# A change to a kernel

A Trainium2 kernel in raw Bass. Each change is traced through the code before it is run; then its result is given, and at the end why.

## The inputs

From the reference program:

~~~python
D_MODEL = 1024
BATCH = 1
SEQ = 1024
DEPTH = 1
DEC_BATCH = 1
DEC_SEQ = 256
PAST_LEN = 128
CHUNK = 128
A_WIDTH = 1024
A_GROUPS = 8
A_GROUP_DIM = A_WIDTH // A_GROUPS
N_HEADS = 8
QK_NOPE_DIM = 128
QK_ROPE_DIM = 64
QK_HEAD_DIM = QK_NOPE_DIM + QK_ROPE_DIM
V_HEAD_DIM = 128
Q_LORA_RANK = 256
KV_LORA_RANK = 128
ROPE_THETA = 10000.0
Q_BLOCK = 128
N_EXPERTS = 16
EXPERT_FF = 1024
CAPACITY_FACTOR = 2
NORM_EPS = 1e-6
OFF_UV = 0
OFF_CQ = OFF_UV + 2 * A_WIDTH
OFF_CKV = OFF_CQ + Q_LORA_RANK
OFF_KR = OFF_CKV + KV_LORA_RANK
OFF_GA = OFF_KR + QK_ROPE_DIM
OFF_GB = OFF_GA + D_MODEL
IN_COLS = OFF_GB + D_MODEL
kernel_name = "hybrid_gmlp_mla_ec_encoder"
_drawn_inputs = setup_inputs
def setup_inputs(seed: int = 0) -> dict:
    key = jax.random.key(seed)
    ks = jax.random.split(key, 24)
    def nrm(k, shape, fan_in):
        return jax.random.normal(k, shape, jnp.float32) * (fan_in ** -0.5)
    def gain(k, shape):
        return 1.0 + 0.02 * jax.random.normal(k, shape, jnp.float32)
    L = DEPTH
    return {
        "x_prompt": jax.random.normal(ks[0], (BATCH, SEQ, D_MODEL), jnp.float32),
        "x_sample": jax.random.normal(ks[1], (DEC_BATCH, DEC_SEQ, D_MODEL), jnp.float32),
        "norm1_g": gain(ks[2], (L, D_MODEL)),
        "w_in": nrm(ks[3], (L, D_MODEL, IN_COLS), D_MODEL),
        "v_norm_g": gain(ks[4], (L, A_WIDTH)),
        "w_spatial": nrm(ks[5], (L, A_GROUPS, CHUNK, CHUNK), CHUNK),
        "b_spatial": gain(ks[6], (L, A_GROUPS, CHUNK)),
        "w_a_out": nrm(ks[7], (L, A_WIDTH, D_MODEL), A_WIDTH),
        "q_norm_g": gain(ks[8], (L, Q_LORA_RANK)),
        "w_uq": nrm(ks[9], (L, Q_LORA_RANK, N_HEADS * QK_HEAD_DIM), Q_LORA_RANK),
        "kv_norm_g": gain(ks[10], (L, KV_LORA_RANK)),
        "w_ukv": nrm(ks[11], (L, KV_LORA_RANK, N_HEADS * (QK_NOPE_DIM + V_HEAD_DIM)), KV_LORA_RANK),
        "q_head_g": gain(ks[12], (L, QK_HEAD_DIM)),
        "k_head_g": gain(ks[13], (L, QK_HEAD_DIM)),
        "w_b_out": nrm(ks[14], (L, N_HEADS * V_HEAD_DIM, D_MODEL), N_HEADS * V_HEAD_DIM),
        "w_out": nrm(ks[15], (L, D_MODEL, D_MODEL), D_MODEL),
        "norm2_g": gain(ks[16], (L, D_MODEL)),
        "w_router": nrm(ks[17], (L, D_MODEL, N_EXPERTS), D_MODEL),
        "w_gate": nrm(ks[18], (L, N_EXPERTS, D_MODEL, EXPERT_FF), D_MODEL),
        "w_up": nrm(ks[19], (L, N_EXPERTS, D_MODEL, EXPERT_FF), D_MODEL),
        "w_down": nrm(ks[20], (L, N_EXPERTS, EXPERT_FF, D_MODEL), EXPERT_FF),
    }
def setup_inputs(seed=0):
    import zlib
    import numpy as np
    out = dict(_drawn_inputs(seed))
    spreads = {}
    factors = {'norm1_g': 2.998,
     'v_norm_g': 5.293,
     'b_spatial': 5.695,
     'q_norm_g': 8.0,
     'kv_norm_g': 8.0,
     'q_head_g': 8.0,
     'k_head_g': 8.0,
     'norm2_g': 3.229}
    for name, (base, spread) in spreads.items():
        noise = np.random.default_rng([zlib.crc32(name.encode()), seed]).standard_normal(out[name].shape)
        drawn = base * np.exp(spread * noise) if base else spread * noise
        out[name] = __import__('jax').numpy.asarray(drawn.astype(out[name].dtype))
    for name, factor in factors.items():
        out[name] = (out[name] * factor).astype(out[name].dtype)
    return out
~~~

## The kernel

This version passes the check below. Parts that the changes do not touch are left out, as marked.

~~~python
from contextlib import ExitStack
import concourse.bass as bass
from concourse import mybir
F32 = mybir.dt.float32
F32R = mybir.dt.float32r
U32 = mybir.dt.uint32
ALU = mybir.AluOpType
ACT = mybir.ActivationFunctionType
AX_X = mybir.AxisListType.X
P = 128
D = 1024
KD = D // P
TP, TS = 1024, 256
T = TP + TS
NCH = T // P
NCH_P = TP // P
BLOCKS = [(0, 512), (512, 512), (1024, 256)]
BANK = 512
H = 8
NOPE, ROPE = 128, 64
HEAD = NOPE + ROPE
QR, KVR = 256, 128
# ... lines 23 to 27 left out
E = 16
# ... lines 29 to 34 left out
def build(nc, x_p, x_s, norm1_g, w_in, v_norm_g, w_spatial, b_spatial, w_a_out, q_norm_g, w_uq,
# ... lines 36 to 38 left out
    with ctx:
        def sem(name):
            return ctx.enter_context(nc.semaphore(name))
        def sb(stack, name, shape, dt=F32):
            return stack.enter_context(nc.sbuf_tensor(name, shape, dt))
        def f32(ap):
            return ap.bitcast(F32)
# ... lines 46 to 53 left out
        def bank(b, n=BANK, w=1):
            return PS[:, b * BANK:b * BANK + n * w]
        def lin_set(j, b):
            o = 3 * BANK * j + BLOCKS[b][0]
            return PS[:, o:o + BLOCKS[b][1]]
        def lin_all(j):
            return PS[:, 3 * BANK * j:3 * BANK * j + T]
        ident = sb(ctx, "ident", [P, P])
        ones = sb(ctx, "ones", [P, P])
# ... lines 63 to 66 left out
        gq = small[:, 11:12]
        gqr = small[:, 12:13]
        gk = small[:, 13:14]
# ... lines 70 to 78 left out
        rq_v = small[:, 96:106]
        rq_s = small[:, 106:116]
        rq_r = small[:, 116:126]
        rq = small[:, 126:136]
        mx = small[:, 136:146]
        nmx = small[:, 146:156]
        psumr = small[:, 156:166]
        prec = small[:, 166:176]
# ... lines 87 to 92 left out
        epsc = small[:, 209:210]
        rk_v = small[:, 210:220]
        rk_s = small[:, 220:230]
        rk_r = small[:, 230:240]
        spare = small[:, 240:241]
# ... lines 98 to 103 left out
        with ExitStack() as s:
# ... lines 105 to 110 left out
            with ExitStack() as s2:
                tab_q = sb(s2, "tab_q", [P, T])
                cq_hi = sb(s2, "cq_hi", [P, 2, T], F32R)
                cq_lo = sb(s2, "cq_lo", [P, 2, T], F32R)
                ckv = sb(s2, "ckv", [P, T])
                krf = sb(s2, "krf", [P, T])
                sq_kr = sb(s2, "sq_kr", [P, T])
                ckv_hi = sb(s2, "ckv_hi", [P, T], F32R)
                ckv_lo = sb(s2, "ckv_lo", [P, T], F32R)
# ... lines 120 to 131 left out
                with ExitStack() as s3:
# ... lines 133 to 135 left out
                    akv_raw = sb(s3, "akv_raw", [P, 256])
                    ak_hi = sb(s3, "ak_hi", [P, P], F32R)
                    ak_lo = sb(s3, "ak_lo", [P, P], F32R)
                    kf = sb(s3, "kf", [P, T])
                    diag = sb(s3, "diag", [P, T])
                    prob = sb(s3, "prob", [P, 2, TP])
# ... lines 142 to 178 left out
        with ExitStack() as s:
            q_hi = sb(s, "q_hi", [P, T], F32R)
            q_lo = sb(s, "q_lo", [P, T], F32R)
            qr2 = sb(s, "qr2", [P, T], F32R)
            k_hi = sb(s, "k_hi", [P, T], F32R)
            k_lo = sb(s, "k_lo", [P, T], F32R)
            kr2 = sb(s, "kr2", [P, T], F32R)
            krl = sb(s, "krl", [P, T], F32R)
            v_hi = sb(s, "v_hi", [P, T], F32R)
            v_lo = sb(s, "v_lo", [P, T], F32R)
            pt_hi = sb(s, "pt_hi", [P, NCH_P, BANK], F32R)
            pt_lo = sb(s, "pt_lo", [P, NCH_P, BANK], F32R)
# ... lines 191 to 196 left out
        ut = gt[:, 0, :]
        sq_q, sq_qr, sq_k = stg[:, 0, :], gt[:, 0, :], gt[:, 1, :]
        rt1, rt2 = stg[0:ROPE, 1, :], prob[:, :, :].rearrange("p a n -> p (a n)")[0:ROPE, 0:T]
        rt3 = diag[0:ROPE, :]
        names = """consts params n1_ssq n1_small n1_xn n1_tr n1_h n1_hi n1_lo
            w_in0 w_in1 w_hi_s w_lo_s blk evac stored0 stored1 v_sq v_acc
# ... lines 203 to 210 stand in the diff
           ix_g ix_s gath tx_pe txs_pe xh_act xl_dve xs_dve silu_p silu_s mul_p mul_s th_pe ths_pe hh_act
# ... lines 212 to 218 stand in the diff
            return n + credit.get(name, 0)
        w_in_s = [S["w_in0"], S["w_in1"]]
        stored = [S["stored0"], S["stored1"]]
        x_in_s = [sem(f"x_loaded{n}") for n in range(5)]
        ld_in = [S["ld_in0"], S["ld_in1"]]
        gt_in = [S["gt_in0"], S["gt_in1"]]
        def mm3(pe, out, lh, ll, rh, rl, first, last):
            pe.matmul(out, lh, rh, start=first, stop=False)
            pe.matmul(out, lh, rl, start=False, stop=False)
            return pe.matmul(out, ll, rh, start=False, stop=last)
# ... lines 229 to 250 left out
            return 48 * e + (16 * (n // 4))
        def run_frames(eng, frame):
            frame(0)
            frame(1)
            with eng.Fori(2, E - 1) as e:
# ... lines 256 to 262 stand in the diff
            def load_w(g, j, view):
                sp.wait_ge(S["w_lo_s"], g - 1)
                sp.dma_start(w_raw[:, j], view).then_inc(w_in_s[j], 16)
            col = lambda a: a.rearrange("(p o) -> p o", o=1)
            for n in range(5):
# ... lines 268 to 271 left out
            for dst, src in ((g1c, norm1_g.rearrange("(k p) -> p k", p=P)),
                             (gqn, q_norm_g.rearrange("(k p) -> p k", p=P)), (gkvn, col(kv_norm_g)),
                             (gq, col(q_head_g)[0:NOPE]), (gqr[0:64], col(q_head_g)[NOPE:HEAD]),
                             (gqr[64:96], col(q_head_g)[NOPE + 32:HEAD]),
                             (gqr[96:128], col(q_head_g)[NOPE:NOPE + 32]),
                             (gk, col(k_head_g)[0:NOPE]), (gkr[0:64], col(k_head_g)[NOPE:HEAD]),
# ... lines 278 to 287 left out
            sp.dma_start(tab_q[:], rope_cs).then_inc(S["params"], 16)
            for kind, g0 in (("v", G_V), ("u", G_U)):
                with sp.Fori(0, KD // 2) as i:
# ... lines 291 to 295 left out
            with sp.Fori(0, KD) as i:
# ... lines 297 to 311 left out
            with sp.Fori(1, KD // 2) as i:
                for j in range(2):
                    sp.wait_ge(S["ld_lo"], at("ld_lo", 2 * i + (j - 1)))
# ... lines 315 to 324 left out
            with sp.Fori(0, H) as h:
                sp.wait_ge(S["ap_pe"], at("ap_pe", PE_STEPS * h))
                sp.dma_start(aq_raw[:, :, 0:HEAD], uq[:, :, bass.ds(h * HEAD, HEAD)]).then_inc(S["aw_in"], 16)
                sp.dma_start(aq_raw[:, :, 192:224], uq[:, :, bass.ds(h * HEAD + (NOPE + 32), 32)]).then_inc(S["aw_in"], 16)
                sp.dma_start(aq_raw[:, :, 224:256], uq[:, :, bass.ds(h * HEAD + NOPE, 32)]).then_inc(S["aw_in"], 16)
                sp.dma_start(akv_raw[:], w_ukv[:, bass.ds(h * 256, 256)]).then_inc(S["aw_in"], 16)
            for j in range(2):
                load_w(G_B + j, j, w_tile("b", j))
            sp.wait_ge(S["ap_pe"], at("ap_pe", PE_STEPS * H))
            sp.wait_ge(S["ap_dve"], at("ap_dve", DVE_STEPS * H))
            sp.wait_ge(S["ap_act"], at("ap_act", ACT_STEPS * H))
            sp.wait_ge(S["o_st0"], at("o_st0", 32 * (H - 1)))
            sp.wait_ge(S["o_st1"], at("o_st1", 16 * (H - 1)))
            sp.dma_start(o_all[:, 0:H - 1], o_d[0:H - 1].rearrange("h p t -> p h t")).then_inc(S["o_back"], 16)
            for j in range(2):
                sp.dma_start(gt[:, j, :], g_d[KD + j]).then_inc(gt_in[j], 16)
            sp.wait_ge(S["o_st0"], at("o_st0", 32 * H))
            sp.wait_ge(S["o_st1"], at("o_st1", 16 * H))
            sp.dma_start(o_all[:, H - 1], o_d[H - 1]).then_inc(S["o_back_last"], 16)
            for j in range(2):
                sp.wait_ge(stored[j], 16 * 20)
            sp.wait_ge(S["tl_dve"], at("tl_dve", NCH * H))
            for n, (k0, k1) in enumerate(((0, 2), (2, KD))):
                sp.dma_start(z_all[:, k0:k1], za_d[k0:k1].rearrange("k p t -> p k t")).then_inc(S[f"za_in{n}"], 16)
# ... lines 349 to 353 left out
            sp.wait_ge(S["ld_lo"], at("ld_lo", 2 * KD))
            sp.dma_start(x2[:, 0:NCH_P], x_view[0]).then_inc(S["x2_in"], 16)
            sp.dma_start(x2[:, NCH_P:NCH], x_view[1]).then_inc(S["x2_in"], 16)
# ... lines 357 to 359 left out
            sp.wait_ge(S["ld_lo"], at("ld_lo", 3 * KD))
# ... lines 361 to 367 left out
            sp.dma_start(y_p.rearrange("(c p) d -> p c d", p=P), x2[:, 0:NCH_P]).then_inc(S["y_out"], 16)
            sp.dma_start(y_s.rearrange("(c p) d -> p c d", p=P), x2[:, NCH_P:NCH]).then_inc(S["y_out"], 16)
# ... lines 370 to 382 left out
        def _(pool):
            def settled():
                pool.sem_inc(S["passed_pool"], 1)
            for n, c in credit.items():
                pool.sem_inc(S[n], c)
            pool.memset(ones[:], 1.0).then_inc(S["consts"], 1)
            pool.memset(ident[:], 1.0).then_inc(S["consts"], 1)
            pool.memset(epsc, EPS).then_inc(S["consts"], 1)
# ... lines 391 to 393 left out
            with pool.Fori(0, NCH // 2) as i:
                for j in range(2):
                    pool.wait_ge(S["n1_hi"], 2 * i + (j + 1))
                    pool.tensor_tensor(act_lo[:, :, bass.ds((2 * i + j) * P, P)], htmp[:, j],
                                       f32(act_hi[:, :, bass.ds((2 * i + j) * P, P)]),
                                       ALU.subtract).then_inc(S["n1_lo"], 1)
            def split(g, j, loads):
                pool.wait_ge(w_in_s[j], 16 * loads)
                pool.wait_ge(S["blk"], 3 * (g - 1)) if not isinstance(g, int) or g > 1 else None
                settled()
                pool.tensor_scalar(w_hi[:, j], w_raw[:, j], 1.0, 0.0, ALU.mult, ALU.add).then_inc(S["w_hi_s"], 1)
                pool.wait_ge(S["w_hi_s"], g + 1)
                pool.tensor_tensor(w_lo[:, j], w_raw[:, j], f32(w_hi[:, j]), ALU.subtract).then_inc(S["w_lo_s"], 1)
            for g in range(4):
                split(g, g % 2, [1, 1, 2, 4][g])
            def split_loop(g0):
                with pool.Fori(0, KD // 2) as i:
                    for j in range(2):
                        split(g0 + 2 * i + j, j, i + (g0 // 2 + 1 + 2 * j))
            split_loop(G_V)
            split_loop(G_U)
            with pool.Fori(0, KD) as i:
# ... lines 416 to 429 stand in the diff
                if q == 0:
                    pool.wait_ge(S["blk"], 3 * G_OUT)
                elif q == 1:
                    pool.wait_ge(S["ld_lo"], at("ld_lo", 3 * KD))
                else:
                    pool.wait_ge(S["out_pe"], (q - 1) * NCH)
                for j in range(2):
                    g = G_OUT + 2 * q + j
                    pool.wait_ge(w_in_s[j], 16 * (g // 2 + 1 + 2 * j))
                    settled()
                    pool.tensor_scalar(wh[:, j], w_raw[:, j], 1.0, 0.0, ALU.mult, ALU.add).then_inc(S["w_hi_s"], 1)
                    pool.wait_ge(S["w_hi_s"], g + 1)
                    pool.tensor_tensor(wl[:, j], w_raw[:, j], f32(wh[:, j]), ALU.subtract).then_inc(S["w_lo_s"], 1)
            def gather(e):
# ... lines 444 to 446 left out
                settled()
# ... lines 448 to 450 left out
                settled()
# ... lines 452 to 454 left out
            def scatter(e):
                settled()
# ... lines 457 to 461 left out
                settled()
                pool.indirect_dma_start(y_p, bass.IndirectOffsetOnAxis(ap=ixs_p[:, 0:1], axis=0), ob_p[:], None,
                                        compute_op=ALU.add).then_inc(S["scat"], 16)
                pool.indirect_dma_start(y_s, bass.IndirectOffsetOnAxis(ap=ixs_s[:, 0:1], axis=0), ob_s[:], None,
                                        compute_op=ALU.add).then_inc(S["scat"], 16)
# ... lines 467 to 481 left out
        def _(pe):
# ... lines 483 to 508 left out
            for n, (src, need, sem_) in enumerate(((rs_v, 4, "c_dve"), (krf, 5, "c_dve"), (acc_v, KD, "v_acc"))):
# ... lines 510 to 518 left out
            with pe.Fori(0, KD) as i:
                def gating(j, b):
                    t0, tn = BLOCKS[b]
# ... lines 522 to 548 left out
            def lin_split(g0, n0, between=None):
# ... lines 550 to 552 left out
                for k in range(KD):
                    pe.wait_ge(S["ld_lo"], at("ld_lo", n0 + k + 1))
                    for j in range(2):
                        for b, (t0, tn) in enumerate(BLOCKS):
                            last = mm3(pe, lin_set(j, b), w_hi[:, j, k], w_lo[:, j, k],
# ... lines 558 to 560 left out
                                if between:
                                    between(0, j, b)
                with pe.Fori(1, KD // 2) as i:
                    for j in range(2):
                        lin(g0 + 2 * i + j, j, (lambda b: between(i, j, b)) if between else None)
# ... lines 566 to 576 stand in the diff
                            last = pe.matmul(out[:, c:c + 1], src[:, c * P:(c + 1) * P], ones[0:src.shape[0], 0:1],
                                             start=(n == 0), stop=(n == len(parts) - 1))
                    last.then_inc(S["ap_pe"], 1)
                def project_q(half, j):
                    for b, (t0, tn) in enumerate(BLOCKS):
                        for k in range(2):
                            w = slice(half * P, half * P + P)
                            last = mm3(pe, lin_set(j, b), aq_hi[:, k, w], aq_lo[:, k, w],
                                       cq_hi[:, k, t0:t0 + tn], cq_lo[:, k, t0:t0 + tn], k == 0, k == 1)
# ... lines 586 to 637 stand in the diff
                    t0, tn = BLOCKS[b]
                    k0, kn = keys(t0 // P)
                    pe.wait_ge(S["tl_dve"], at("tl_dve", NCH * h + (t0 + tn) // P))
                    pe.wait_ge(S["ov_act"], at("ov_act", 3 * h + max(b - 1, 0)))
                    for k in range(kn // P):
                        v = slice(k0 + k * P, k0 + (k + 1) * P)
# ... lines 644 to 657 stand in the diff
                t = slice(c * P, (c + 1) * P)
                last = mm3(pe, bank(acc)[:, 0:QN], act_hi[:, k, t], act_lo[:, k, t], wh[:, :, k], wl[:, :, k],
                           k == 0, k == KD - 1)
                if k == KD - 1:
                    last.then_inc(S["out_pe"], 1)
# ... lines 663 to 668 left out
            for k in range(KD):
                pe.wait_ge(S["ld_lo"], at("ld_lo", 2 * KD + k + 1))
# ... lines 671 to 705 left out
            for n, src in enumerate((topv[:, 0], topv[:, 1], topf[:, 0], topf[:, 1])):
# ... lines 707 to 735 left out
            def frame(e):
                is0, is1, is_last = (isinstance(e, int) and e == v for v in (0, 1, E))
                for n, (kind, ee, kk, q, slot) in enumerate(pieces(e)):
# ... lines 739 to 766 left out
                    more = not (isinstance(e, int) and e >= E - 1)
# ... lines 768 to 785 left out
        def _(act):
            for n in range(NCH):
# ... lines 788 to 791 left out
                act.activation(xn[:, n % 2], x_in[:, n], ACT.Square, accum_out=ssq1[:, n:n + 1]).then_inc(S["n1_ssq"], 1)
            act.wait_ge(S["n1_small"], 1)
            act.activation(std1, var1, ACT.Sqrt).then_inc(S["n1_small"], 1)
            with act.Fori(0, NCH // 2) as i:
                for j in range(2):
                    act.wait_ge(S["n1_h"], 2 * i + (j + 1))
                    act.activation(act_hi[:, :, bass.ds((2 * i + j) * P, P)], htmp[:, j], ACT.Copy).then_inc(S["n1_hi"], 1)
            dst = [ct[:, 0, :], ct[:, 1, :], ckv[:], ct[:, 2, :]]
            act.wait_ge(S["n1_lo"], NCH)
            for g in range(4):
                for b, (t0, tn) in enumerate(BLOCKS):
                    act.wait_ge(S["blk"], 3 * g + b + 1)
                    act.activation(dst[g][:, t0:t0 + tn], lin_set(g % 2, b), ACT.Copy).then_inc(S["evac"], 1)
            def evac(g, j, func, out, uses, guard=None):
                for b, (t0, tn) in enumerate(BLOCKS):
# ... lines 807 to 812 left out
                    act.activation(stg[:, j, t0:t0 + tn], lin_set(j, b), func).then_inc(S["evac"], 1)
# ... lines 814 to 821 left out
            rs = [rs_v, krf, rs_v]
            for n in range(3):
                for b, (t0, tn) in enumerate(BLOCKS):
# ... lines 825 to 829 left out
                    act.activation(rs[n][:, t0:t0 + tn], bank(6 + q % 2, tn), ACT.Sqrt, bias=epsc,
                                   scale=1.0 / (QR, KVR, D)[n]).then_inc(S["c_stev"], 1)
            for m in range(2):
                act.wait_ge(S["c_dve"], 9 + m)
                act.activation(cq_hi[:, m], ct[:, m, :], ACT.Copy, scale=gqn[:, m:m + 1]).then_inc(S["c_act"], 1)
            act.wait_ge(S["c_dve"], 13)
            act.activation(ckv_hi[:], ckv[:], ACT.Copy).then_inc(S["c_act"], 1)
            with act.Fori(0, KD // 2) as i:
                for j in range(2):
                    evac(2 * i + (G_U + j), j, ACT.Gelu, u_d[2 * i + j], i + 4)
            with act.Fori(0, KD) as i:
                def gated(j):
                    g = 2 * i + (G_GATE + j)
                    for b, (t0, tn) in enumerate(BLOCKS):
# ... lines 844 to 846 left out
                        act.activation(stg[:, j, t0:t0 + tn], lin_set(j, b), ACT.Sigmoid).then_inc(S["evac"], 1)
                        if j == 0:
# ... lines 849 to 851 left out
                            act.activation(vtok[:, t0:t0 + tn], bank(6 + b % 2, tn), ACT.Copy).then_inc(S["sp_tok"], 1)
                            if b == 2:
                                act.activation(wsT[:], bank(6)[:, 2 * P:3 * P], ACT.Copy).then_inc(S["sp_tok"], 1)
# ... lines 855 to 861 left out
            with act.Fori(0, KD // 2) as i:
                for j in range(2):
                    act.wait_ge(ld_in[j], 16 * i + 16)
                    act.activation(act_hi[:, 2 * i + j, :], stg[:, j, :], ACT.Copy).then_inc(S["ld_hi"], 1)
            with act.Fori(0, KD // 2) as i:
                for j in range(2):
                    act.wait_ge(S["evac"], 6 * i + (3 * G_A + 3 * j + 3))
                    act.dma_start(za_d[2 * i + j], stg[:, j, :]).then_inc(stored[j], 16)
# ... lines 870 to 911 stand in the diff
                    o = (c % NCH_P) % 4 * P
# ... lines 913 to 919 stand in the diff
                    st = S[f"o_st{slot}"]
                    act.wait_ge(S["pv_pe"], at("pv_pe", 3 * h + (b + 1)))
                    act.wait_ge(st, 32 + (16 * h if slot else 32 * h + (16 if b else 0)))
                    act.activation(ostg[:, slot, 0:tn], bank(6 + slot, tn), ACT.Copy).then_inc(S["ov_act"], 1)
                    act.wait_ge(S["ov_act"], at("ov_act", 3 * h + (b + 1)))
# ... lines 925 to 933 left out
            act.wait_ge(S["pv_pe"], at("pv_pe", 3 * H))
            act.wait_ge(S["o_back"], 16)
            with act.Fori(0, H - 1) as h:
                act.activation(act_hi[:, h, :], o_all[:, h, :], ACT.Copy).then_inc(S["ld_hi"], 1)
            act.wait_ge(S["o_back_last"], 16)
            act.activation(act_hi[:, H - 1, :], o_all[:, H - 1, :], ACT.Copy).then_inc(S["ld_hi"], 1)
            act.wait_ge(S["blk"], 3 * G_OUT)
            with act.Fori(0, KD) as k:
                act.wait_ge(S["z_sum"], at("z_sum", k + 1))
                act.activation(act_hi[:, k, :], z_all[:, k, :], ACT.Copy).then_inc(S["ld_hi"], 1)
            for n in range(NCH + 1):
                if n < NCH:
# ... lines 946 to 948 left out
                    act.activation(stg[:, n % 2, 0:D], x2[:, n, :], ACT.Square, accum_out=ssq2[:, n:n + 1]).then_inc(S["r_ssq"], 1)
                    act.wait_ge(S["r_ssq"], n + 1)
                    act.activation(std2[:, n:n + 1], ssq2[:, n:n + 1], ACT.Sqrt, bias=epsc,
                                   scale=1.0 / D).then_inc(S["r_std"], 1)
                if n > 0:
# ... lines 954 to 957 left out
                    act.activation(h2T[:, m], bank(2 * m, D), ACT.Copy).then_inc(S["r_hT"], 1)
            act.wait_ge(S["r_dve"], 2)
            act.activation(aff[:], lg[:], ACT.Exp).then_inc(S["r_exp"], 1)
            act.wait_ge(S["a_t"], 1)
            act.activation(affT[:], PS[0:E, 0:T], ACT.Copy).then_inc(S["a_T"], 1)
            def frame(e):
                is0, is1, is_last = (isinstance(e, int) and e == v for v in (0, 1, E))
                more = not (isinstance(e, int) and e >= E - 1)
                for n, (kind, ee, kk, q, slot) in enumerate(pieces(e)):
# ... lines 967 to 974 left out
                    act.activation(ehi[:, pt], raw[:, slot], ACT.Copy).then_inc(S["e_hi"], 1)
# ... lines 976 to 989 left out
            def rows_hi(e):
                act.wait_ge(S["tx_pe"], e + 1)
                act.activation(xT_hi[:], bank(0, D), ACT.Copy).then_inc(S["xh_act"], 1)
            def hidden(e):
                act.wait_ge(S["th_pe"], e + 1)
                act.activation(hT_hi[:], bank(2, D), ACT.Copy).then_inc(S["hh_act"], 1)
# ... lines 996 to 1004 left out
        def _(dve):
# ... lines 1006 to 1034 left out
            def step(i_, n):
# ... lines 1036 to 1047 left out
            with dve.Fori(0, KD // 2) as i:
                for j in range(2):
# ... lines 1050 to 1052 left out
                    dve.tensor_tensor(acc_v[:], acc_v[:], sq_v, ALU.add).then_inc(S["v_acc"], 1)
# ... lines 1054 to 1064 left out
            step(dve.tensor_tensor(krf[0:ROPE], krf[0:ROPE], ct[0:ROPE, 2, :], ALU.add), 16)
            for m in range(2):
                dve.wait_ge(S["c_act"], m + 1)
                step(dve.scalar_tensor_tensor(out=cq_lo[:, m], in0=ct[:, m, :], scalar=gqn[:, m:m + 1],
                                              in1=f32(cq_hi[:, m]), op0=ALU.mult, op1=ALU.subtract), 17 + m)
            dve.wait_ge(S["c_act"], 3)
            step(dve.tensor_tensor(ckv_lo[:], ckv[:], f32(ckv_hi[:]), ALU.subtract), 19)
            dve.wait_ge(S["params"], 16 * 13)
            dve.wait_ge(S["c_stev"], 9)
            step(dve.tensor_scalar(tab_q[:], tab_q[:], gqr, None, ALU.mult), 20)
            step(dve.reciprocal(rs_v[:], rs_v[:]), 21)
            with dve.Fori(0, KD) as i:
# ... lines 1077 to 1081 left out
                for b, (t0, tn) in enumerate(BLOCKS):
                    dve.wait_ge(S["sp_m"], at("sp_m", 3 * i + (b + 1)))
                    dve.scalar_tensor_tensor(
# ... lines 1085 to 1087 left out
                        op1=ALU.add).then_inc(S["sp_act"], 1)
# ... lines 1089 to 1091 left out
            with dve.Fori(0, KD // 2) as i:
                for j in range(2):
                    dve.wait_ge(S["ld_hi"], 2 * i + (j + 1))
                    dve.tensor_tensor(act_lo[:, 2 * i + j, :], stg[:, j, :], f32(act_hi[:, 2 * i + j, :]),
                                      ALU.subtract).then_inc(S["ld_lo"], 1)
            dve.wait_ge(S["ld_lo"], at("ld_lo", KD))
            def split_lo(n0, src):
                with dve.Fori(0, KD) as k:
                    dve.wait_ge(S["ld_hi"], k + (n0 + 1))
                    dve.tensor_tensor(act_lo[:, k, :], src[:, k, :], f32(act_hi[:, k, :]),
                                      ALU.subtract).then_inc(S["ld_lo"], 1)
            def gate_a(i, j, g, uses):
# ... lines 1104 to 1106 left out
                for b, (t0, tn) in enumerate(BLOCKS):
                    dve.wait_ge(S["blk"], 3 * g + (b + 1))
                    dve.tensor_tensor(stg[:, j, t0:t0 + tn], lin_set(j, b), gt[:, j, t0:t0 + tn],
                                      ALU.mult).then_inc(S["evac"], 1)
            with dve.Fori(0, KD // 2) as i:
                for j in range(2):
                    gate_a(i, j, 2 * i + (G_A + j), 16 * i + 16 * 2 * KD)
# ... lines 1114 to 1185 stand in the diff
                        top(c)
# ... lines 1187 to 1193 stand in the diff
                for b, (t0, tn) in enumerate(BLOCKS):
                    dve.wait_ge(S["blk"], 3 * g + (b + 1))
                    dve.tensor_tensor(gt[:, j, t0:t0 + tn], lin_set(j, b), gt[:, j, t0:t0 + tn],
                                      ALU.mult).then_inc(S["evac"], 1)
                dve.wait_ge(S["evac"], 3 * g + 3)
                z = z_all[:, 2 * i + j, :]
                dve.tensor_tensor(z, z, gt[:, j, :], ALU.add).then_inc(S["z_sum"], 1)
# ... lines 1201 to 1204 left out
            with dve.Fori(1, KD // 2) as i:
# ... lines 1206 to 1209 left out
            def residual(q, c, acc):
                dve.wait_ge(S["out_pe"], q * NCH + (c + 1))
                x = x2[:, c, bass.ds(q * QN, QN)]
                dve.tensor_tensor(x, bank(acc)[:, 0:QN], x, ALU.add).then_inc(S["x2_dve"], 1)
            for c in range(NCH):
                residual(0, c, c if c < 8 else 4 + c % 2)
            with dve.Fori(1, QS - 1) as q:
# ... lines 1217 to 1236 left out
            rstep(dve.tensor_reduce(lmx, logit, AX_X, ALU.max), 1)
            rstep(dve.tensor_tensor(lg[:], logit, lmx.unsqueeze(2).to_broadcast([P, NCH, E]), ALU.subtract), 2)
            dve.wait_ge(S["r_exp"], 1)
            rstep(dve.tensor_reduce(lsum, aff[:], AX_X, ALU.add), 3)
# ... lines 1241 to 1264 left out
            dve.tensor_scalar(rows[:, 2], bank(3)[:, 3 * E:4 * E], float(TP), None, ALU.add).then_inc(S["rows_s"], 1)
            dve.wait_ge(S["rows_s"], 5)
            dve.wait_ge(S["y_out"], 32)
            def frame(e):
                is0, is1, is_last = (isinstance(e, int) and e == v for v in (0, 1, E))
                more = not (isinstance(e, int) and e >= E - 1)
# ... lines 1271 to 1328 left out
def kernel(**inputs):
# ... lines 1330 to 1339 left out
    for name, a in arrays.items():
        args.append(nc.dram_tensor(name, a.shape, mybir.dt.from_np(a.dtype), kind="ExternalInput").ap())
    args.append(nc.dram_tensor("y_p", (TP, D), F32, kind="ExternalOutput").ap())
    args.append(nc.dram_tensor("y_s", (TS, D), F32, kind="ExternalOutput").ap())
# ... lines 1344 to 1346 left out
~~~

## The check

Each version is built for the chip and then run in the instruction-level simulator with its race detector on. The run must end, and the outputs must be finite and agree with the reference within bounds. A version can fail by a data race, a semaphore race, a deadlock, NaN or inf, wrong values, a read of memory that it has not written, or a refusal by the build. The simulator fills memory that was never written with NaN and refuses most reads of bytes that still belong to an earlier tile. The race detector takes semaphore waits and drains, with what follows from them, as order. Queue order serves between TensorE's matmuls and transposes, except in the row-tile case below; on another engine it does not order a compute instruction's write after an earlier compute instruction's read, whatever the distance. It also counts as data races, when nothing orders them, two engines on one PSUM bank and 32-partition quadrant, reads included; two matmuls from different row tiles of one tiling mode into one bank and quadrant; and two Pool instructions in which different Q7 cores both read or both write the same 16 partitions, the cores being counted from each operand's start partition. A wait on an engine's compute instruction covers its earlier compute instructions. Most reads of SBUF or PSUM bytes last written under another tensor's name are refused, padding included.

## Change 1, to the kernel above

~~~diff
--- before.py
+++ after.py
@@ -203,8 +203,8 @@
             c_dve c_act c_sta c_stev
             sp_vin sp_wsin sp_uin sp_bin sp_vn sp_t sp_tok sp_m sp_act sp_y sp_stored
             ld_in0 ld_in1 ld_hi ld_lo gt_in0 gt_in1 o_back o_back_last za_in0 za_in1 z_sum
-            aw_in aw_hi aw_lo ap_pe ap_act ap_dve
-            qk_pe mx_dve nm_dve ex_act rc_dve pr_dve t_pe th_act tl_dve pv_pe ov_act o_st0 o_st1
+            aw_in aw_hi aw_lo ap_pe ap_act ap_dve krl_pool
+            qk_pe mx_dve nm_dve ex_act rc_dve pr_pool t_pe th_act tl_dve pv_pe ov_act o_st0 o_st1
             x2_in out_pe x2_dve
             r_in rt_pe0 r_ssq r_std r_rec r_h r_t r_hT r_exp r_dve y_out h_out0 h_out1 a_t a_T tk rt_pe rows_s
             e_in0 e_in1 e_in2 e_in3 e_hi e_lo e_pe g_ap g_as u_ap u_as d_ap d_as
@@ -212,7 +212,7 @@
             hl_dve hs_dve ob_act ob_dve scat passed_pool passed_pe""".split()
         S = {n: sem(n) for n in names}
         credit = {n: 2 for n in """sp_t sp_y sp_m sp_act sp_tok sp_vn aw_lo aw_hi ap_pe ap_act ap_dve
-            qk_pe mx_dve nm_dve ex_act rc_dve pr_dve t_pe th_act tl_dve pv_pe ov_act ld_lo
+            qk_pe mx_dve nm_dve ex_act rc_dve pr_pool t_pe th_act tl_dve pv_pe ov_act ld_lo
             z_sum""".split()}
         credit.update(o_st0=32, o_st1=32, sp_stored=32)
         def at(name, n):
@@ -256,7 +256,21 @@
                 frame(e)
             frame(E - 1)
             frame(E)
-        PE_STEPS, ACT_STEPS, DVE_STEPS = 17, 11, 17
+        def numbered(steps):
+            out, n = {}, 0
+            for step in steps.split():
+                name, _, width = step.partition(":")
+                n += int(width or 1)
+                out[name] = n
+            return out, n
+        PE_STEP, PE_STEPS = numbered("k:3 q:3 sum_k v:3 scale_k:3 qr0 qr1 qr2 sum_q")
+        ACT_STEP, ACT_STEPS = numbered(
+            "sq_k kf sqrt_table sq_q q_hi rk_s v_hi sq_qr0 k_hi sq_qr1 kr2_up sq_qr2 kr2_down qr2_up rq_s exp_table")
+        DVE_STEP, DVE_STEPS = numbered("rk_v q_lo rk_r diag v_lo kf rt3 rt_0:2 k_lo rt_1:2 rt_2:2 rt1 qr2_down rq_v rq_r rq")
+        def s_bank(c):
+            return 3 if c == NCH - 1 else 2 * (c % 2)
+        def t_bank(c):
+            return 5 if c == NCH - 1 else 4
         block = ctx.enter_context(nc.Block())
         @block.sync
         def _(sp):
@@ -416,14 +430,30 @@
                 split(G_GATE + 2 * i, 0, i + (G_GATE // 2 + 1))
                 split(G_GATE + 2 * i + 1, 1, i + (G_GATE // 2 + 3))
             split_loop(G_A)
-            with pool.Fori(0, H) as h:
+            def head_weights(h):
                 pool.wait_ge(S["aw_in"], 64 * h + 64)
                 settled()
+                pool.tensor_scalar(ak_hi[:], akv_raw[:, 0:P], 1.0, 0.0, ALU.mult, ALU.add).then_inc(S["aw_hi"], 1)
                 pool.tensor_scalar(aq_hi[:], aq_raw[:], 1.0, 0.0, ALU.mult, ALU.add).then_inc(S["aw_hi"], 1)
-                pool.tensor_scalar(ak_hi[:], akv_raw[:, 0:P], 1.0, 0.0, ALU.mult, ALU.add).then_inc(S["aw_hi"], 1)
                 pool.wait_ge(S["aw_hi"], at("aw_hi", 2 * h + 2))
+                pool.tensor_tensor(ak_lo[:], akv_raw[:, 0:P], f32(ak_hi[:]), ALU.subtract).then_inc(S["aw_lo"], 1)
                 pool.tensor_tensor(aq_lo[:], aq_raw[:], f32(aq_hi[:]), ALU.subtract).then_inc(S["aw_lo"], 1)
-                pool.tensor_tensor(ak_lo[:], akv_raw[:, 0:P], f32(ak_hi[:]), ALU.subtract).then_inc(S["aw_lo"], 1)
+            def head(h, more):
+                pool.wait_ge(S["ap_act"], at("ap_act", ACT_STEPS * h + ACT_STEP["kr2_up"]))
+                settled()
+                pool.tensor_tensor(krl[0:ROPE], rt3, f32(kr2[0:ROPE]), ALU.subtract).then_inc(S["krl_pool"], 1)
+                for c in range(NCH):
+                    n = TP if c < NCH_P else TS
+                    pool.wait_ge(S["rc_dve"], at("rc_dve", NCH * h + (c + 1)))
+                    settled()
+                    pool.tensor_scalar(prob[:, c % 2, 0:n], prob[:, c % 2, 0:n], prec[:, c:c + 1], None,
+                                       ALU.mult).then_inc(S["pr_pool"], 1)
+                    if c == 4 and more:
+                        head_weights(h + 1)
+            head_weights(0)
+            with pool.Fori(0, H - 1) as h:
+                head(h, True)
+            head(H - 1, False)
             split_loop(G_B)
             for q in range(QS):
                 wh, wl = (w_hi, w_lo) if q % 2 == 0 else (w2_hi, w2_lo)
@@ -566,11 +596,16 @@
             lin_split(G_A, 0)
             pe.wait_ge(S["evac"], 3 * G_B)
             pe.wait_ge(S["c_dve"], 22)
-            with pe.Fori(0, H) as h:
-                def dve(n):
-                    pe.wait_ge(S["ap_dve"], at("ap_dve", DVE_STEPS * h + n))
-                def acts(n):
-                    pe.wait_ge(S["ap_act"], at("ap_act", ACT_STEPS * h + n))
+            def project_k(h):
+                pe.wait_ge(S["aw_lo"], at("aw_lo", 2 * h + 1))
+                for b, (t0, tn) in enumerate(BLOCKS):
+                    mm3(pe, lin_set(0, b), ak_hi[:], ak_lo[:], ckv_hi[:, t0:t0 + tn],
+                        ckv_lo[:, t0:t0 + tn], True, True).then_inc(S["ap_pe"], 1)
+            def head(h, more):
+                def dve(name):
+                    pe.wait_ge(S["ap_dve"], at("ap_dve", DVE_STEPS * h + DVE_STEP[name]))
+                def acts(name):
+                    pe.wait_ge(S["ap_act"], at("ap_act", ACT_STEPS * h + ACT_STEP[name]))
                 def column_sums(out, parts):
                     for c in range(NCH):
                         for n, src in enumerate(parts):
@@ -586,52 +621,54 @@
                         last.then_inc(S["ap_pe"], 1)
                 pe.wait_ge(S["aw_lo"], at("aw_lo", 2 * h + 2))
                 pe.wait_ge(S["tl_dve"], at("tl_dve", NCH * h))
-                for b, (t0, tn) in enumerate(BLOCKS):
-                    mm3(pe, lin_set(1, b), ak_hi[:], ak_lo[:], ckv_hi[:, t0:t0 + tn],
-                        ckv_lo[:, t0:t0 + tn], True, True).then_inc(S["ap_pe"], 1)
-                project_q(0, 0)
-                acts(1)
+                project_q(0, 1)
+                acts("sq_k")
                 pe.wait_ge(S["ov_act"], at("ov_act", 3 * h))
                 column_sums(bank(6), (sq_k, sq_kr[0:ROPE]))
-                dve(1)
-                project_q(1, 1)
-                dve(5)
-                for b, (t0, tn) in enumerate(BLOCKS):
-                    pe.matmul(lin_set(0, b), ones[:], diag[:, t0:t0 + tn], start=True,
-                              stop=True).then_inc(S["ap_pe"], 1)
-                dve(7)
+                acts("kf")
                 for b, (t0, tn) in enumerate(BLOCKS):
                     for c in range(t0, t0 + tn, P):
-                        last = pe.matmul(lin_all(1)[:, c:c + P], ckv[:, c:c + P], akv_raw[:, P:2 * P],
+                        last = pe.matmul(lin_all(0)[:, c:c + P], ckv[:, c:c + P], akv_raw[:, P:2 * P],
                                          start=True, stop=True)
                     last.then_inc(S["ap_pe"], 1)
+                dve("diag")
+                for b, (t0, tn) in enumerate(BLOCKS):
+                    pe.matmul(lin_set(1, b), ones[:], diag[:, t0:t0 + tn], start=True,
+                              stop=True).then_inc(S["ap_pe"], 1)
+                dve("v_lo")
+                project_q(1, 0)
+                acts("sq_qr2")
                 column_sums(bank(7), (sq_q, sq_qr[0:ROPE]))
-                acts(9)
-                dve(13)
+                acts("k_hi")
+                dve("rt_2")
                 def keys(c):
                     return (0, TP) if c < NCH_P else (TP, TS)
                 def scores(c):
                     k0, kn = keys(c)
-                    if c == 1:
-                        dve(17)
                     pe.wait_ge(S["ex_act"], at("ex_act", NCH * h + (c - 1)))
                     q = slice(c * P, (c + 1) * P)
+                    halves = []
                     for o in range(0, kn, BANK):
                         n = min(BANK, kn - o)
-                        k = slice(k0 + o, k0 + o + n)
-                        out = bank(2 * (c % 2) + o // BANK, n)
+                        halves.append((bank(s_bank(c) + o // BANK, n), slice(k0 + o, k0 + o + n)))
+                    for out, k in halves:
                         pe.matmul(out, q_hi[:, q], k_hi[:, k], start=True, stop=False)
                         pe.matmul(out, q_hi[:, q], k_lo[:, k], start=False, stop=False)
                         pe.matmul(out, q_lo[:, q], k_hi[:, k], start=False, stop=False)
+                    if c == 0:
+                        acts("qr2_up")
+                        dve("qr2_down")
+                        pe.wait_ge(S["krl_pool"], h + 1)
+                    for out, k in halves:
                         pe.matmul(out, qr2[:, q], kr2[:, k], start=False, stop=False)
                         last = pe.matmul(out, qr2[:, q], krl[:, k], start=False, stop=True)
                     last.then_inc(S["qk_pe"], 1)
                 def turn(c):
                     kn = keys(c)[1]
-                    pe.wait_ge(S["pr_dve"], at("pr_dve", NCH * h + (c + 1)))
-                    pe.wait_ge(S["tl_dve"], at("tl_dve", NCH * h + c))
+                    pe.wait_ge(S["pr_pool"], at("pr_pool", NCH * h + (c + 1)))
+                    pe.wait_ge(S["tl_dve"], at("tl_dve", NCH * h + min(c, NCH - 2)))
                     for k in range(kn // P):
-                        last = pe.transpose(bank(4, TP)[:, k * P:(k + 1) * P],
+                        last = pe.transpose(bank(t_bank(c), kn)[:, k * P:(k + 1) * P],
                                             prob[:, c % 2, k * P:(k + 1) * P], ident[:])
                     last.then_inc(S["t_pe"], 1)
                 def values(b):
@@ -644,14 +681,23 @@
                         last = mm3(pe, bank(6 + b % 2, tn), v_hi[:, v], v_lo[:, v], pt_hi[:, k, 0:tn],
                                    pt_lo[:, k, 0:tn], k == 0, k == kn // P - 1)
                     last.then_inc(S["pv_pe"], 1)
-                for c in range(NCH + 2):
-                    if c < NCH:
-                        scores(c)
-                    if c in (6, 10):
-                        values(c // 4 - 1)
+                for c in range(NCH):
+                    scores(c)
+                    if c == 6:
+                        values(0)
                     if c > 1:
                         turn(c - 2)
+                if more:
+                    pe.wait_ge(S["ex_act"], at("ex_act", NCH * h + (NCH - 1)))
+                    project_k(h + 1)
+                values(1)
+                turn(NCH - 2)
+                turn(NCH - 1)
                 values(2)
+            project_k(0)
+            with pe.Fori(0, H - 1) as h:
+                head(h, True)
+            head(H - 1, False)
             lin_split(G_B, KD)
             def out_product(q, c, k, acc):
                 wh, wl = (w_hi, w_lo) if q % 2 == 0 else (w2_hi, w2_lo)
@@ -870,42 +916,50 @@
             for j in range(2):
                 act.wait_ge(stored[j], 16 * 20)
             with act.Fori(0, H) as h:
-                a0, d0, p0 = ACT_STEPS * h, DVE_STEPS * h, PE_STEPS * h
-                def own(n):
-                    act.wait_ge(S["ap_act"], at("ap_act", a0 + n))
-                def dve(n):
-                    act.wait_ge(S["ap_dve"], at("ap_dve", d0 + n))
-                def products(n):
-                    act.wait_ge(S["ap_pe"], at("ap_pe", p0 + n))
+                def own(name):
+                    act.wait_ge(S["ap_act"], at("ap_act", ACT_STEPS * h + ACT_STEP[name]))
+                def dve(name):
+                    act.wait_ge(S["ap_dve"], at("ap_dve", DVE_STEPS * h + DVE_STEP[name]))
+                def products(name):
+                    act.wait_ge(S["ap_pe"], at("ap_pe", PE_STEPS * h + PE_STEP[name]))
                 def done(i_):
                     i_.then_inc(S["ap_act"], 1)
-                products(3)
-                done(act.activation(sq_k, lin_all(1), ACT.Square))
-                products(6)
-                done(act.activation(sq_q, lin_all(0), ACT.Square))
-                done(act.activation(q_hi[:], lin_all(0), ACT.Copy, scale=gq))
-                dve(2)
+                def sq_rotary(b):
+                    t0, tn = BLOCKS[b]
+                    products(f"qr{b}")
+                    done(act.activation(sq_qr[0:ROPE, t0:t0 + tn], lin_set(0, b)[0:ROPE], ACT.Square))
+                products("k")
+                done(act.activation(sq_k, lin_all(0), ACT.Square))
+                done(act.activation(kf[:], lin_all(0), ACT.Copy, scale=gk))
+                done(act.activation(spare, epsc, ACT.Sqrt))
+                products("q")
+                done(act.activation(sq_q, lin_all(1), ACT.Square))
+                done(act.activation(q_hi[:], lin_all(1), ACT.Copy, scale=gq))
+                dve("rk_v")
                 done(act.activation(rk_s, rk_v, ACT.Sqrt))
-                products(10)
-                done(act.activation(sq_qr[0:ROPE], lin_all(1)[0:ROPE], ACT.Square))
-                dve(8)
+                products("v")
+                done(act.activation(v_hi[:], lin_all(0), ACT.Copy))
+                sq_rotary(0)
+                dve("kf")
                 done(act.activation(k_hi[:], kf[:], ACT.Copy))
-                dve(9)
+                sq_rotary(1)
+                dve("rt3")
                 done(act.activation(kr2[0:ROPE], rt3, ACT.Copy))
+                sq_rotary(2)
                 done(act.activation(kr2[ROPE:P], rt3, ACT.Copy))
-                dve(10)
+                dve("rt1")
                 done(act.activation(qr2[0:ROPE], rt1, ACT.Copy))
-                dve(14)
+                dve("rq_v")
                 done(act.activation(rq_s, rq_v, ACT.Sqrt))
-                products(16)
-                done(act.activation(v_hi[:], lin_all(1), ACT.Copy))
+                own("rq_s")
+                done(act.activation(spare, epsc, ACT.Exp))
                 def keys(c):
                     return TP if c < NCH_P else TS
                 def expo(c):
                     n = keys(c)
                     act.wait_ge(S["nm_dve"], at("nm_dve", NCH * h + (c + 1)))
                     act.wait_ge(S["t_pe"], at("t_pe", NCH * h + (c - 1)))
-                    act.activation(prob[:, c % 2, 0:n], bank(2 * (c % 2), n), ACT.Exp, bias=nmx[:, c:c + 1],
+                    act.activation(prob[:, c % 2, 0:n], bank(s_bank(c), n), ACT.Exp, bias=nmx[:, c:c + 1],
                                    scale=rq[:, c:c + 1], accum_out=psumr[:, c:c + 1]).then_inc(S["ex_act"], 1)
                 def high(c):
                     n = keys(c) // P
@@ -913,7 +967,7 @@
                     act.wait_ge(S["t_pe"], at("t_pe", NCH * h + (c + 1)))
                     if c in (0, 4, 8):
                         act.wait_ge(S["pv_pe"], at("pv_pe", 3 * h + c // 4))
-                    act.activation(pt_hi[:, 0:n, o:o + P], bank(4, n * P), ACT.Copy).then_inc(S["th_act"], 1)
+                    act.activation(pt_hi[:, 0:n, o:o + P], bank(t_bank(c), n * P), ACT.Copy).then_inc(S["th_act"], 1)
                 def out(b):
                     t0, tn = BLOCKS[b]
                     slot = b % 2
@@ -1114,72 +1168,69 @@
             dve.wait_ge(S["blk"], 3 * G_B)
             dve.memset(f32(krl[ROPE:P]), 0.0).then_inc(S["c_dve"], 1)
             with dve.Fori(0, H) as h:
-                a0, d0, p0 = ACT_STEPS * h, DVE_STEPS * h, PE_STEPS * h
-                def own(n):
-                    dve.wait_ge(S["ap_dve"], at("ap_dve", d0 + n))
-                def acts(n):
-                    dve.wait_ge(S["ap_act"], at("ap_act", a0 + n))
-                def products(n):
-                    dve.wait_ge(S["ap_pe"], at("ap_pe", p0 + n))
+                def own(name):
+                    dve.wait_ge(S["ap_dve"], at("ap_dve", DVE_STEPS * h + DVE_STEP[name]))
+                def acts(name):
+                    dve.wait_ge(S["ap_act"], at("ap_act", ACT_STEPS * h + ACT_STEP[name]))
+                def products(name):
+                    dve.wait_ge(S["ap_pe"], at("ap_pe", PE_STEPS * h + PE_STEP[name]))
                 def done(i_):
                     i_.then_inc(S["ap_dve"], 1)
-                acts(1)
-                done(dve.tensor_scalar(kf[:], lin_all(1), gk, None, ALU.mult))
-                products(7)
+                def turned(b):
+                    t0, tn = BLOCKS[b]
+                    t = slice(t0, t0 + tn)
+                    acts(f"sq_qr{b}")
+                    done(dve.tensor_tensor(rt1[:, t], lin_set(0, b)[0:ROPE], tab_q[0:ROPE, t], ALU.mult))
+                    done(dve.tensor_tensor(rt2[:, t], lin_set(0, b)[ROPE:P], tab_q[ROPE:P, t], ALU.mult))
+                products("sum_k")
                 done(dve.tensor_scalar(rk_v, bank(6, NCH), 1.0 / HEAD, EPS, ALU.mult, ALU.add))
-                acts(3)
-                done(dve.scalar_tensor_tensor(out=q_lo[:], in0=lin_all(0), scalar=gq, in1=f32(q_hi[:]),
+                acts("q_hi")
+                done(dve.scalar_tensor_tensor(out=q_lo[:], in0=lin_all(1), scalar=gq, in1=f32(q_hi[:]),
                                               op0=ALU.mult, op1=ALU.subtract))
-                acts(4)
+                acts("rk_s")
                 done(dve.reciprocal(rk_r, rk_s))
-                own(4)
+                own("rk_r")
                 done(dve.tensor_tensor(diag[:].rearrange("p (c t) -> p c t", t=P),
                                        ident[:].unsqueeze(1).to_broadcast([P, NCH, P]),
                                        rk_r.unsqueeze(2).to_broadcast([P, NCH, P]), ALU.mult))
-                acts(5)
-                done(dve.tensor_tensor(rt1, lin_all(1)[0:ROPE], tab_q[0:ROPE], ALU.mult))
-                done(dve.tensor_tensor(rt2, lin_all(1)[ROPE:P], tab_q[ROPE:P], ALU.mult))
-                products(13)
-                done(dve.tensor_tensor(kf[:], kf[:], lin_all(0), ALU.mult))
-                done(dve.tensor_tensor(rt3, krf[0:ROPE], lin_all(0)[0:ROPE], ALU.mult))
-                own(9)
+                acts("v_hi")
+                done(dve.tensor_tensor(v_lo[:], lin_all(0), f32(v_hi[:]), ALU.subtract))
+                products("scale_k")
+                done(dve.tensor_tensor(kf[:], kf[:], lin_all(1), ALU.mult))
+                done(dve.tensor_tensor(rt3, krf[0:ROPE], lin_all(1)[0:ROPE], ALU.mult))
+                turned(0)
+                acts("k_hi")
+                done(dve.tensor_tensor(k_lo[:], kf[:], f32(k_hi[:]), ALU.subtract))
+                turned(1)
+                turned(2)
+                own("rt_2")
                 done(dve.tensor_tensor(rt1, rt1, rt2, ALU.add))
-                acts(6)
-                done(dve.tensor_tensor(k_lo[:], kf[:], f32(k_hi[:]), ALU.subtract))
-                acts(7)
-                done(dve.tensor_tensor(krl[0:ROPE], rt3, f32(kr2[0:ROPE]), ALU.subtract))
-                acts(9)
+                acts("qr2_up")
                 done(dve.tensor_tensor(qr2[ROPE:P], rt1, f32(qr2[0:ROPE]), ALU.subtract))
-                products(17)
+                products("sum_q")
                 done(dve.tensor_scalar(rq_v, bank(7, NCH), 1.0 / HEAD, EPS, ALU.mult, ALU.add))
-                acts(10)
+                acts("rq_s")
                 done(dve.reciprocal(rq_r, rq_s))
-                own(15)
+                own("rq_r")
                 done(dve.tensor_scalar(rq, rq_r, SCALE, None, ALU.mult))
-                acts(11)
-                done(dve.tensor_tensor(v_lo[:], lin_all(1), f32(v_hi[:]), ALU.subtract))
-                own(17)
+                own("rq")
                 def keys(c):
                     return TP if c < NCH_P else TS
                 def top(c):
                     n = keys(c)
                     dve.wait_ge(S["qk_pe"], at("qk_pe", NCH * h + (c + 1)))
-                    dve.tensor_reduce(mx[:, c:c + 1], bank(2 * (c % 2), n), AX_X, ALU.max).then_inc(S["mx_dve"], 1)
+                    dve.tensor_reduce(mx[:, c:c + 1], bank(s_bank(c), n), AX_X, ALU.max).then_inc(S["mx_dve"], 1)
                     dve.wait_ge(S["mx_dve"], at("mx_dve", NCH * h + (c + 1)))
                     dve.tensor_scalar(nmx[:, c:c + 1], mx[:, c:c + 1], rq[:, c:c + 1], -1.0, ALU.mult,
                                       ALU.mult).then_inc(S["nm_dve"], 1)
-                def norm(c):
-                    n = keys(c)
+                def inverse(c):
                     dve.wait_ge(S["ex_act"], at("ex_act", NCH * h + (c + 1)))
                     dve.reciprocal(prec[:, c:c + 1], psumr[:, c:c + 1]).then_inc(S["rc_dve"], 1)
-                    dve.wait_ge(S["rc_dve"], at("rc_dve", NCH * h + (c + 1)))
-                    dve.tensor_scalar(prob[:, c % 2, 0:n], prob[:, c % 2, 0:n], prec[:, c:c + 1], None,
-                                      ALU.mult).then_inc(S["pr_dve"], 1)
                 def low(c):
                     n = keys(c) // P
                     o = (c % NCH_P) % 4 * P
                     dve.wait_ge(S["th_act"], at("th_act", NCH * h + (c + 1)))
-                    dve.tensor_tensor(pt_lo[:, 0:n, o:o + P], bank(4, n * P).rearrange("p (k q) -> p k q", q=P),
+                    dve.tensor_tensor(pt_lo[:, 0:n, o:o + P], bank(t_bank(c), n * P).rearrange("p (k q) -> p k q", q=P),
                                       f32(pt_hi[:, 0:n, o:o + P]), ALU.subtract).then_inc(S["tl_dve"], 1)
                 for c in range(NCH + 2):
                     if c < NCH:
@@ -1187,7 +1238,7 @@
                     if c > 1:
                         low(c - 2)
                     if c < NCH:
-                        norm(c)
+                        inverse(c)
             split_lo(KD, o_all)
             def gate_b(i, j, g):
                 dve.wait_ge(gt_in[j], 16 * i + (16 * KD // 2 + 16))
~~~

### Trace

1. Hunks in order.
 - Names and credit: `krl_pool` is new and uncredited; `pr_dve` becomes `pr_pool`, credit 2.
 - Step tables, `s_bank` and `t_bank` are new.
 - Pool: head weights with ak before aq, krl, and scaling of `prob`.
 - PE: K goes to banks 0-2, Q to 3-5, V to 0-2, the scale to 3-5, rotary Q to 0-2. `project_k(h+1)` moves into the tail of head h.
 - ACT: `kf`, block-wise `sq_qr`, and table warmers on `spare`.
 - DVE: block-wise `rt1`/`rt2`, `inverse`, moved V; krl and the scaling are gone.

2. Do the counts match?
 - PE: k 3, q 6, sum_k 7, v 10, scale_k 13, qr0..2 14..16, sum_q 17. The code issues 3+3+1+3+3+3+1 increments. `project_q` increments inside its block loop.
 - ACT: sq_k 1, kf 2, sqrt_table 3, sq_q 4, q_hi 5, rk_s 6, v_hi 7, sq_qr0 8, k_hi 9, sq_qr1 10, kr2_up 11, sq_qr2 12, kr2_down 13, qr2_up 14, rq_s 15, exp_table 16. The `done` calls follow that order.
 - DVE: rk_v 1, q_lo 2, rk_r 3, diag 4, v_lo 5, kf 6, rt3 7, rt_0 9, k_lo 10, rt_1 12, rt_2 14, rt1 15, qr2_down 16, rq_v 17, rq_r 18, rq 19. They match.
 - SP multiplies the same constants by H.

3. Head weights. At c == 4 Pool waits `aw_in` 64(h+1)+64. SP issues those loads only after `ap_pe` reaches 17(h+1), so head h's PE reads of `ak_*`, `aq_*` and `akv_raw[:, P:2P]` are finished. For h=0 the value is 17 plus credit 2, reached at sum_q, before scores(0). `ak_lo` is the first `aw_lo` increment, so 2h+1 is the right wait for `project_k`, and 2h+2 covers aq. Pool never blocks on something behind its own c=5 scaling, so no cycle forms here.

4. Does the early `project_k(h+1)` hit live scores in banks 0-2? Scores 7 use banks 2,3, scores 8 bank 0, and scores 9 bank 3. Scores 9 wait `ex_act` 10h+8, so exp 7 is finished with bank 3. `project_k` waits 10h+9, so exp 8 is finished, and its max came before it through `nm_dve`. Max and exp 9 read bank 3 only. The banks are disjoint.

5. Transposes. Turn 7 fills banks 4,5. Turn 8 (256 columns) uses bank 4 and waits `tl_dve` 10h+8, which is low(7) done. Turn 9 uses bank 5 with `min(9, 8)` = 8, again low(7). ACT and DVE reading bank 4 for c=8 do not touch bank 5. `high` and `low` use the same `t_bank(c)`. `high(8)` still waits `pv_pe` 3h+2, and values(1) precedes turn(8), so `pt_hi` is safe.

6. Next head start. PE waits `tl_dve` 10(h+1), then writes banks 3-5. Low(9) follows `inverse(9)`, which waited for exp 9, so bank 3 is free; banks 4,5 are read out. `column_sums(bank(6))` keeps the `ov_act` wait.

7. Bank reuse within the head.
 - V enters banks 0-2 after `acts("kf")`, and ACT alone has read K there.
 - The scale enters 3-5 after diag (4). Diag lies after q_lo (2), and after rk_s, which comes after q_hi on ACT.
 - Rotary enters 0-2 after `v_lo`, which itself waited for `v_hi`.
 - Block b is read by ACT, then by DVE after `acts(f"sq_qr{b}")`. PE or ACT may be on another block, which is another bank.
 - scores(0) waits rt_2 (14) and k_hi, so banks 0,1 are free; bank 3 for scores(1) is free since kf and rt3 are steps 6 and 7.

8. Is there a cycle in the preparation? sq_qr0 needs qr0, which needs v_lo. k_hi needs DVE kf, which needs scale_k, issued before rotary. sq_qr2 needs kr2_up, which needs rt3. DVE turned(1) needs ACT 10, turned(2) needs 12. qr2_up needs rt1 (15). sum_q needs ACT 12 only. rq_s needs 17, rq_r needs 15 of ACT. Each points backward. values(1) in the tail needs low(7), whose DVE turn follows max 9, and scores 9 were issued earlier.

9. krl on Pool. The wait on kr2_up covers `kr2[0:ROPE]`, and rt3 since ACT waited for it. Operands start at partition 0 in SBUF, legal for Pool. Old krl readers: kr2_up follows products of this head, which PE issues after every score of the previous head. PE waits `krl_pool` h+1 before the krl product, so uncredited 1 for h=0 is right. Next head's diag write comes after `qk_pe`, which follows that wait, so the rt3 read is ordered.

10. Does SP still cover krl's read of `diag` before loading `o_all`? SP waits ap_pe, ap_dve, ap_act; in the last head none of those implies `krl_pool` 8. It matters only if `o_all` lies over `diag`. The placement of `o_all` is left out. The s2 tensors from `tab_q` to `sq_kr` total 40 KiB, exactly [8, T] fp32, and `diag` lies beyond them. `z_all` waits `tl_dve` 10H, which does imply the krl read. The printed lines show no overlap, but this remains a risk.

11. `prob` on Pool. For c, `rc_dve` 10h+c+1 follows DVE's `ex_act` wait, so both exp output and `prec` are ready. Turn waits `pr_pool`; exp c+2 waits `t_pe`. At c=9 the slot is 1, freed by turn 7. The rt2 view over `prob` is written after low(9), which follows turn 9, and is read before `nm_dve`. The race is closed in both directions.

12. `kf` and `spare`. ACT writes kf; DVE multiplies it after scale_k, and PE had waited `acts("kf")` before that. The next kf write follows k_hi and k_lo through the scores. The Exp warmer waits `own("rq_s")`, which covers the Sqrt write; next Sqrt follows `ex_act` of this head through `project_k`. For head 0, no earlier use of `spare` is printed.

13. Scores split. The two halves are in separate banks, each opened once with start and closed once, so the Trainium skill's PSUM warning about one `first_mm` clearing another group's bits does not apply. `acts("qr2_up")` (14) covers kr2_down (13). V is ready for values because v_lo (5) is below 14. Dropping `dve(17)` at c == 1 loses nothing.

14. Weighing: counts, banks and waits agree. The riskiest new access is Pool's read of rt3, closed by `pe.wait_ge(S["krl_pool"], h + 1)` for later heads; for the last head it rests on unseen placement. The forecast is a pass.

Verdict before the run: it passes the check (chance of passing: 82 in 100).

### Result

The version passed the check.

## Why change 1 passed

A near version failed with a data race:

~~~text
RaceCondition: Single-core race (core 0)
WRITE(prob) without proper synchronization with prior op READ(prob) which is PE instruction #3558, but this WRITE is only synchronized with PE instructions through #3533.
Prior Instruction I-2668 :  PE Matmult out=[dt.float32@PS_set+2560:[[4096, 128], [1, 128]]] in=[dt.float32@ident_set:[[128, 128], [1, 128]], dt.float32@prob_set+512:[[2048, 128], [1, 128]]] start_tensor_calc=True stop_tensor_calc=True is_transpose=True tile_size=(128, 128) tile_position=(0, 0) 
[cut]
~~~

From that version to this one:

~~~diff
--- before.py
+++ after.py
@@ -446,5 +446,4 @@
                     n = TP if c < NCH_P else TS
                     pool.wait_ge(S["rc_dve"], at("rc_dve", NCH * h + (c + 1)))
-                    pool.wait_ge(S["t_pe"], at("t_pe", NCH * h + (c - 1)))
                     settled()
                     pool.tensor_scalar(prob[:, c % 2, 0:n], prob[:, c % 2, 0:n], prec[:, c:c + 1], None,
@@ -667,5 +666,5 @@
                 def turn(c):
                     kn = keys(c)[1]
-                    pe.wait_ge(S["pr_pool"], at("pr_dve", NCH * h + (c + 1)))
+                    pe.wait_ge(S["pr_pool"], at("pr_pool", NCH * h + (c + 1)))
                     pe.wait_ge(S["tl_dve"], at("tl_dve", NCH * h + min(c, NCH - 2)))
                     for k in range(kn // P):
~~~

The place where this could most easily break is the move of the scaling to Pool, with its semaphore renamed. `credit` now lists `pr_pool` with 2, and `at` adds `credit.get(name, 0)`. PE's `pe.wait_ge(S["pr_pool"], at("pr_pool", NCH * h + (c + 1)))` therefore asks for 10h+c+3, which is reached only when scaling c is done.

The near version asked `at("pr_dve", ...)`. That name has no credit, so the threshold was 10h+c+1. The two credited increments made it pass after scaling c-2, and the transpose of c could read `prob` before Pool had rewritten it.

The message reports a WRITE(prob) against a PE transpose that reads `prob_set+512` and writes `PS_set+2560`. That is slot 0, k=4, in bank 5, so a turn of an even c below 8. The writer's instruction is cut off; it is likely Pool's scaling of the same c.

The passing version also orders the other direction: exp c waits for `t_pe` of turn c-2, and `rc_dve` of c follows that exp. The deciding rule is in the code: a wait threshold must carry the credit of the semaphore it names.

The trace in hindsight. The forecast was right. Step 11 decided it, through "Turn waits `pr_pool`" and the `t_pe` wait of exp c+2. It did not work out the credit: for h=0, c=0 the threshold is 3, made of 2 credited increments and one scaling. Step 1 noted only that `pr_pool` has credit 2. Step 10 rested on the left-out placement of `o_all`, and step 12 on no earlier use of `spare` standing in the unprinted lines; the pass settles both for the simulator's race detector, not for the chip.

To carry over. When a semaphore is renamed and its thresholds go through a helper that looks up an offset by name with a silent default, check that every wait uses the same name for the semaphore and for the lookup, and compute the first trip's threshold.
